# A change to a kernel

A Trainium2 kernel in Tile. Each change is traced through the code before it is run; then its result is given, and at the end why.

## The inputs

From the reference program:

~~~python
D_MODEL = 2048
BATCH = 1
SEQ = 1024
DEPTH = 1
D_MIX = D_MODEL
D_A = D_MIX // 2
CHUNK = 128
A_GROUPS = 8
A_GROUP_W = D_A // A_GROUPS
D_B = D_MIX - D_A
HEAD_DIM = 64
N_Q_HEADS = D_B // HEAD_DIM
N_KV_HEADS = 4
Q_PER_KV = N_Q_HEADS // N_KV_HEADS
D_KV = N_KV_HEADS * HEAD_DIM
WINDOW = 128
BLOCK = WINDOW
ROPE_THETA = 10000.0
NORM_EPS = 1e-5
SPLIT_SIZES = (D_A, D_A, D_A, D_B, D_KV, D_KV, D_B)
D_IN = sum(SPLIT_SIZES)
kernel_name = "hymba_gmlp_swa_sink_adaln"
_first_inputs = setup_inputs
_narrow_inputs = setup_inputs
~~~

The reference program's inputs, by name, type and shape:

~~~text
x: float32 [1, 1024, 2048]
c: float32 [1, 2048]
w_ada: float32 [1, 2048, 6144]
b_ada: float32 [1, 6144]
norm_g: float32 [1, 2048]
w_in: float32 [1, 2048, 5632]
ln_v_g: float32 [1, 1024]
ln_v_b: float32 [1, 1024]
w_spatial: float32 [1, 8, 128, 128]
b_spatial: float32 [1, 8, 128]
sinks: float32 [1, 16]
w_out: float32 [1, 2048, 2048]
w_ada_final: float32 [2048, 4096]
b_ada_final: float32 [4096]
final_norm_g: float32 [2048]
~~~

## The kernel

This version passes the check below. Parts that the changes do not touch are left out, as marked.

~~~python
from collections import deque
from contextlib import ExitStack
import numpy as np
import concourse.bass as bass
import concourse.tile as tile
from concourse import mybir
from concourse._compat import with_exitstack
F32 = mybir.dt.float32
F32R = mybir.dt.float32r
AF = mybir.ActivationFunctionType
ALU = mybir.AluOpType
P = 128
D = 2048
S = 1024
KT = D // P
EPS = 1e-5
# ... lines 17 to 32 stand in the diff
    def __init__(self):
        self.big, self.half, self.of = deque(), deque(), {}
    def add(self, bigs):
        for b in bigs:
            pair = b[:, :512], b[:, 512:]
            self.of[id(b)] = b, pair
            for x, y in (pair, pair[::-1]):
                self.of[id(x)] = b, y
            self.big.append(b)
    def drop(self, bigs):
        gone = {id(b) for b in bigs}
        assert gone <= {id(b) for b in self.big}, len(gone - {id(b) for b in self.big})
        self.big = deque(b for b in self.big if id(b) not in gone)
    def al2(self):
        if not self.big:
            raise MemoryError(f"{len(self.half)} halves left")
        return self.big.popleft()
    def al(self):
        if not self.half:
            self.half.extend(self.of[id(self.al2())][1])
        return self.half.popleft()
    def fr(self, t):
        b, other = self.of[id(t)]
        if b is t:
            self.big.append(t)
        elif any(x is other for x in self.half):
            self.half = deque(x for x in self.half if x is not other)
            self.big.append(b)
        else:
            self.half.append(t)
def two(t):
    return t.rearrange("p (a b) -> p a b", a=2)
@with_exitstack
def hybrid_layer(ctx: ExitStack, tc: tile.TileContext, A, out):
    nc = tc.nc
    sp, act, dve, pool, pe = nc.sync, nc.scalar, nc.vector, nc.gpsimd, nc.tensor
    sb = ctx.enter_context(tc.tile_pool(name="sb", bufs=1))
    psum = ctx.enter_context(tc.tile_pool(name="psum", bufs=1, space=bass.MemoryType.PSUM))
    dram = ctx.enter_context(tc.tile_pool(name="dram", bufs=1, space=bass.MemoryType.DRAM))
    def st(shape, name):
        return sb.tile(shape, F32, tag=name, name=name)
    smalls, turn = {}, {}
    def sm(w, tag, bufs=4, p=P):
        i = turn.get(tag, 0)
        turn[tag] = i + 1
        key = (tag, i % bufs)
        if key not in smalls:
            smalls[key] = st([p, w], f"{tag}_s{i}")
        return smalls[key]
    banks8 = {t: [psum.tile([P, 512], F32, tag=f"{t}{i}", name=f"{t}{i}") for i in range(4)] for t in ("mm", "att")}
    sc_bank, pt_bank, pv_bank = banks8["att"][:2], banks8["att"][2], banks8["att"][3]
    cols = st([P, NCOL], "cols")
    ident = st([P, P], "ident")
    mask = st([P, 256], "mask")
    ones = st([P, P], "ones")
# ... lines 88 to 90 left out
    mhalf = st([P, 8], "mhalf")
    scale_c, shift_c, gate_c, scf_c, shf_c = (st([P, KT], n) for n in ("scale_c", "shift_c", "gate_c", "scf_c", "shf_c"))
    corr = st([P, 16], "corr")
    corr2 = st([P, 8], "corr2")
    rx = st([P, 8], "rx")
    arenas = [Arena(), Arena(), Arena()]
    def lend(stack, kind, name, n):
        p = stack.enter_context(tc.tile_pool(name=f"p_{name}", bufs=1, reuse_waits="tile"))
        made = [p.tile([P, 1024], F32, tag=f"{name}{i}", name=f"{name}{i}") for i in range(n)]
        arenas[kind].add(made)
        return made
    def al2(kind=0):
        return arenas[kind].al2()
    def al(kind=0):
        return arenas[kind].al()
    def fr(*ts):
        for t in ts:
            next(a for a in arenas if id(t) in a.of).fr(t)
    def halves(t):
        return next(a for a in arenas if id(t) in a.of).of[id(t)][1]
    both, front, heads = ExitStack(), ExitStack(), ExitStack()
    lend(both, 2, "w", NW)
    lend(both, 1, "r", NR)
    lend(both, 0, "f", NF)
    front_r = lend(front, 1, "fr", NB - NW - NR - NF)
# ... lines 116 to 128 stand in the diff
        return r
    def split_w(src, on_pool=False):
        hi, lo = al(2), al(2)
        act.activation(R(hi), src, AF.Copy)
        (pool if on_pool else dve).tensor_tensor(R(lo), src, hi, op=ALU.subtract)
        return hi, lo
    def mod_col(kind, kt, dst):
        at = C_B + 16 * ADA[kind] + kt
        prev = cols[:, at:at + 1]
        for hf in range(2):
            t = al2()
            sp.dma_start(out=t, in_=A["ada"][ADA[kind], kt][:, hf * 1024:hf * 1024 + 1024])
            o = dst if hf else sm(1, "pc")
            dve.tensor_tensor_reduce(t, t, cb[hf], scale=1.0, scalar=prev, op0=ALU.mult, op1=ALU.add, accum_out=o)
            prev = o
            fr(t)
            yield
# ... lines 146 to 159 stand in the diff
        act.activation(t, bank[:KT, :P], AF.Copy)
        sp.dma_start(out=rows_d[i], in_=t)
    def load_row(i, pc, t):
        src = rows_d[i].rearrange("k p -> (k p)")[pc * 512:pc * 512 + 512]
        sp.dma_start(out=t, in_=src.partition_broadcast(P))
        return t
    def mm3(o, lh, ll, rh, rl, first, last, on=False):
        pe.matmul(o, lhsT=lh, rhs=rh, start=first, stop=False, skip_group_check=on)
        pe.matmul(o, lhsT=lh, rhs=rl, start=False, stop=False, skip_group_check=on)
        pe.matmul(o, lhsT=ll, rhs=rh, start=False, stop=last, skip_group_check=on)
    def grab(dst, ps):
        with tc.high_priority():
            act.activation(dst, ps, AF.Copy)
    H = {}
    def feature_major(ps, c, W, kt):
        w = slice(c * P, c * P + P)
        mm3(ps, R(W[0])[:, w], R(W[1])[:, w], R(H[kt][0]), R(H[kt][1]), kt == 0, kt == KT - 1)
    def token_major(ps, t, W, kt, w, opens=True, closes=True):
        tk = slice(t * P, t * P + P)
        mm3(ps, R(H[kt][0])[:, tk], R(H[kt][1])[:, tk], R(W[0])[:, w], R(W[1])[:, w],
            opens and kt == 0, closes and kt == KT - 1)
# ... lines 181 to 190 left out
    bg, side = deque(), []
    credit = [0.0, 0.0]
    def soon():
        return tc.high_priority(600)
    def tick():
        credit[0] += credit[1]
        while credit[0] >= 1 and side:
# ... lines 198 to 201 left out
            except StopIteration:
                side.pop(0)
    def drain():
        while side:
            credit[0] = 1
            tick()
    def background(n):
        while n > 0 and bg:
            try:
                next(bg[0])
# ... lines 212 to 224 stand in the diff
                fr(*W)
            if after_kt is not None:
                after_kt(kt)
            tick()
            if bgn and kt % 2:
                background(bgn[kt // 2 % len(bgn)])
        return banks
    def build_h(h, kt, rb):
        x, hi, lo = al(), al(1), al(1)
        sp.dma_start(out=x, in_=A["xT"][h, kt])
        dve.scalar_tensor_tensor(x, x, scale_c[:, kt:kt + 1], rb, op0=ALU.mult, op1=ALU.mult)
        act.activation(x, x, AF.Identity, bias=shift_c[:, kt:kt + 1])
        sp.dma_start(out=h_d[h, kt], in_=x)
        act.activation(R(hi), x, AF.Copy)
        dve.tensor_tensor(R(lo), x, hi, op=ALU.subtract)
        fr(x)
        H[kt] = hi, lo
    def rope(X1, X2, ta, tb, cos, sin):
        dve.tensor_tensor(ta, X1, cos, op=ALU.mult)
        pool.tensor_tensor(tb, X2, sin, op=ALU.mult)
        dve.tensor_tensor(ta, ta, tb, op=ALU.subtract)
# ... lines 246 to 249 left out
        dve.tensor_tensor(R(ta), ta, X1, op=ALU.subtract)
        act.activation(R(tb), X2, AF.Copy)
        dve.tensor_tensor(R(X2), X2, tb, op=ALU.subtract)
# ... lines 253 to 269 left out
    def v_stage(ps):
        for t in range(4):
            src = ps[t // 2][:, (t % 2) * 256:(t % 2) * 256 + 256].rearrange("p (k d) -> p k d", k=4)
# ... lines 273 to 277 left out
    def scores(h, kv, pair, n, Q):
# ... lines 279 to 282 left out
        lo = P if h == 0 and n == 0 else 0
        mk = mask[:, lo:]
        nm, d2, e2, r2 = sm(2, "nm"), sm(2, "d2"), sm(2, "e2"), sm(2, "r2")
        ps = [p[:, 256 * i + lo:256 * i + 256] for i in range(2)]
# ... lines 287 to 340 left out
    def stack(kv, pair):
        Qs[kv, pair] = q_stack(parts[kv], pair)
    done = [0]
    def attention(h):
        units = [(kv, pair, n) for kv in range(4) for pair in range(2) for n in range(4)]
        p, pt = {}, {}
        for s_ in range(len(units) + 3):
            if 0 <= s_ - 2 < len(units):
                pt[s_ - 2] = probs_t(*p.pop(s_ - 2))
            if 0 <= s_ - 3:
                values(*units[s_ - 3], *pt.pop(s_ - 3))
                done[0] = s_ - 2
            if s_ < len(units):
                kv, pair, n = units[s_]
                p[s_] = scores(h, kv, pair, n, Qs[kv, pair])
                if n == 3:
                    fr(*Qs.pop((kv, pair)))
                    if kv < 3:
                        stack(kv + 1, pair)
                if pair == 0 and n == 2 and kv < 3:
                    rope_q(kv + 1)
            yield
    waiting = []
    def z_mul(h, base, zz):
# ... lines 365 to 371 stand in the diff
            z_mul(*waiting.pop(0)[1:])
    def silu_gate(ps, h, base, need):
        zz = [al() for _ in range(4)]
        for c in range(4):
            with tc.high_priority():
                act.activation(zz[c], ps[c], AF.Silu)
        waiting.append((need, h, base, zz))
        settle()
    def prep_spatial(h):
        wsp, rg = al2(), al2()
        if h:
            sp.dma_start(out=wsp, in_=spat_d[0])
            sp.dma_start(out=rg, in_=spat_d[1])
            return wsp, rg
        w3 = wsp.rearrange("p (g t) -> p g t", g=8)
        sp.dma_start(out=w3, in_=A["wsT"])
        sp.dma_start(out=rg, in_=A["bs"].rearrange("g t -> (g t)").partition_broadcast(P))
        dve.tensor_tensor(w3, w3, tril.unsqueeze(1).broadcast_to((P, 8, P)), op=ALU.mult)
# ... lines 390 to 397 left out
        sp.dma_start(out=spat_d[0], in_=wsp)
        sp.dma_start(out=spat_d[1], in_=rg)
# ... lines 400 to 421 left out
    def spatial(h):
        wsp, rg = prep_spatial(h)
        for g in range(8):
# ... lines 425 to 429 left out
            dve.scalar_tensor_tensor(s.rearrange("p (a b) -> p a b", a=4), b.rearrange("p (a b) -> p a b", a=4),
                                     cols[:, C_LG + g:C_LG + g + 1],
                                     rg[:, g * P:g * P + P].unsqueeze(1).broadcast_to((P, 4, P)),
                                     op0=ALU.mult, op1=ALU.add)
            sp.dma_start(out=s_d[h, g], in_=s)
            fr(s)
            if g % 2:
                yield
        fr(wsp, rg)
        for t in range(4):
            fr(*VA.pop(t))
    ops, wts, stale = {}, {}, []
    sets = [banks8["mm"], banks8["att"]]
    def w_load(u, b):
        name, c = u
        wts[b] = [al2() for _ in range(2)]
        for jj in range(2):
            sp.dma_start(out=two(wts[b][jj]), in_=A["ww"][PAIRS.index(name), c, BLOCKS.index(b), jj])
    def w_sums():
        wts["t2"] = [al2() for _ in range(2)]
        for jj in range(2):
# ... lines 451 to 457 stand in the diff
            dve.tensor_tensor(R(lo), wts[w][jj], hi, op=ALU.subtract)
            ah, al_ = ops[op][jj]
# ... lines 460 to 476 stand in the diff
        made = []
# ... lines 478 to 486 stand in the diff
                    dve.tensor_tensor(total, total, t, op=ALU.subtract if b[0] == "-" else ALU.add)
                    fr(t)
            hi, lo = al2(1), al2(1)
            act.activation(R(hi), total, AF.Copy)
            dve.tensor_tensor(R(lo), total, hi, op=ALU.subtract)
# ... lines 492 to 511 stand in the diff
                    final(q, s, t[s])
        def past(q):
            t = [al() for _ in range(4)]
# ... lines 515 to 581 stand in the diff
            w_load(nxt, "22")
# ... lines 583 to 596 stand in the diff
    act.activation(cb[0], cb[0], AF.Silu)
    for q in range(2):
# ... lines 599 to 611 stand in the diff
        tk = slice((T % 4) * P, (T % 4) * P + P)
        mm3(B8[T], R(hi)[:, tk], R(lo)[:, tk], R(W[0]), R(W[1]), kt == 0, kt == KT - 1)
    for kt in range(KT):
        if kt == 2:
            sp.dma_start(out=ident, in_=A["ident"])
        a = scale_c[:, kt:kt + 1]
        for _ in mod_col("scale", kt, a):
            pass
        if kt % 2 == 0:
            wr = chunk(A["win"][GI["va0"], kt // 2])
        dve.tensor_tensor(a, a, cols[:, C_G + kt:C_G + kt + 1], op=ALU.mult)
        for h in range(2):
            x, hi, lo = al(), al(1), al(1)
            sp.dma_start(out=x, in_=A["xT"][h, kt])
# ... lines 626 to 640 stand in the diff
            va_mm(T, kt, W)
        fr(*W)
    def va_out(i):
        for T in range(8):
            v = al()
            if T % 2:
                with tc.high_priority():
                    dve.tensor_copy(v, B8[T])
            else:
                grab(v, B8[T])
# ... lines 651 to 694 stand in the diff
    dve.tensor_scalar(nsnk, snk, -1.0, None, op0=ALU.mult)
    K1.extend(al(1) for _ in range(4))
    K2.extend(al(1) for _ in range(4))
    V.extend(al(1) for _ in range(5))
    kprev.append(al2(1))
    pring.extend(al() for _ in range(3))
    tt.extend(al() for _ in range(4))
    def gate_bg():
        for kt in range(KT):
            yield from mod_col("gate", kt, gate_c[:, kt:kt + 1])
        to_row(0, gate_c, banks8["att"][3])
    def corr_bg():
        to_row(3, shift_c, banks8["att"][3])
        misc = al()
        for pc in range(4):
            load_row(3, pc, misc)
            for c2 in range(4):
                t = al2()
                sp.dma_start(out=t, in_=A["wvaT"][pc, c2])
                for i in range(2):
                    c = 2 * c2 + i
                    acc_ = corr[:, c:c + 1] if pc % 2 else corr2[:, c:c + 1]
                    prev = 0.0 if pc == 0 else (corr2 if pc % 2 else corr)[:, c:c + 1]
                    ti = t[:, 512 * i:512 * i + 512]
                    dve.tensor_tensor_reduce(ti, ti, misc, scale=1.0, scalar=prev,
                                             op0=ALU.mult, op1=ALU.add, accum_out=acc_)
                fr(t)
# ... lines 722 to 735 stand in the diff
        cs[:] = [al(), al()]
        for i, n in enumerate(("cos", "sin")):
            sp.dma_start(out=cs[i], in_=A[n][h])
        kk = [al() for _ in range(4)]
        for kv in range(4):
            YB[kv] = al(), al()
        for i in range(2):
            grab(kk[2 + i], kq["kv"][i])
        def q_grab(ps, kvs):
            for i in range(4):
                grab(YB[kvs[i // 2]][i % 2], ps[i])
        q_grab(kq["q0"], (0, 1))
        kparts = rope(kk[2], kk[3], kk[0], kk[1], *cs)
        k_stack(kparts, 0)
        rope_q(0)
        stack(0, 0)
        v_stage(kq["kv"][2:])
        stack(0, 1)
        for j in range(1, 4):
            k_stack(kparts, j)
        fr(*kk)
        side.append(attention(h))
        def start(kt):
# ... lines 759 to 767 stand in the diff
                background(1)
        ln = norm_v(h)
# ... lines 770 to 776 stand in the diff
        side.append(spatial(h))
        drain()
        fr(*cs)
    bg.append(corr_bg())
# ... lines 781 to 812 stand in the diff
        sp.dma_start(out=m, in_=s_d[h, f])
        pool.tensor_tensor(t, t, m, op=ALU.mult)
        sp.dma_start(out=us_d[h, f], in_=t)
        fr(m, t)
    def z_final(q, s, t):
        h, f = q // 2, 4 * (q % 2) + s
        m = al()
# ... lines 820 to 885 stand in the diff
    from concourse.bass_utils import run_bass_kernel_spmd
    def col(v):
        return np.asarray(v).reshape(-1, P).T
    x = np.asarray(x).reshape(S, D)
    w_ada = np.asarray(w_ada)[0]
    w_fin = np.asarray(w_ada_final)
    b_ada = np.asarray(b_ada)[0]
    b_fin = np.asarray(b_ada_final)
    w_in = np.asarray(w_in)[0]
    w_out = np.asarray(w_out)[0]
    parts = [w_ada[:, D:2 * D], w_ada[:, :D], w_ada[:, 2 * D:], w_fin[:, D:], w_fin[:, :D]]
    biases = [b_ada[D:2 * D], b_ada[:D], b_ada[2 * D:], b_fin[D:], b_fin[:D]]
    ada = np.stack([p.T.reshape(KT, P, D) for p in parts])
    cols = np.concatenate([col(np.asarray(norm_g)[0])] + [col(b) for b in biases]
                          + [col(final_norm_g), col(np.asarray(ln_v_g)[0]), col(np.asarray(ln_v_b)[0])], axis=1)
    u, va, za = w_in[:, :1024], w_in[:, 1024:2048], w_in[:, 2048:3072]
    q, k, v, zb = w_in[:, 3072:4096], w_in[:, 4096:4352], w_in[:, 4352:4608], w_in[:, 4608:]
    qp = q.reshape(D, 4, 4, 2, 32).transpose(0, 1, 3, 2, 4).reshape(D, 1024)
    kp = k.reshape(D, 4, 2, 32).transpose(0, 2, 1, 3).reshape(D, 256)
# ... lines 905 to 915 stand in the diff
    sin = np.tile(np.sin(ang).T, (4, 1)).reshape(P, 2, 512).transpose(1, 0, 2)
    qi, kj = np.arange(P)[:, None], np.arange(256)[None, :]
    rel = qi + P - kj
    ok = (rel >= 0) & (rel < P)
    mask = np.where(ok, 0.0, NEG).astype(np.float32)
    arrays = {
        "xT": x.T.reshape(KT, P, 2, 512).transpose(2, 0, 1, 3),
        "xn": x.reshape(8, P, D),
        "c": np.asarray(c).reshape(D),
        "ada": ada,
        "cols": cols,
# ... lines 927 to 932 stand in the diff
        "cos": cos, "sin": sin, "mask": mask,
        "ident": np.eye(P, dtype=np.float32),
        "tril": np.triu(np.ones((P, P), np.float32)),
    }
    arrays = {n: np.ascontiguousarray(a) for n, a in arrays.items()}
    nc = bacc.Bacc("TRN2", target_bir_lowering=False, num_devices=1, dynamic_dma_scratch_size=1024)
    A = {n: nc.dram_tensor(n, a.shape, mybir.dt.from_np(a.dtype), kind="ExternalInput").ap() for n, a in arrays.items()}
    out = nc.dram_tensor("out", (8, P, D), F32, kind="ExternalOutput").ap()
    with tile.TileContext(nc) as tc:
        hybrid_layer(tc, A, out)
    r = run_bass_kernel_spmd(nc, [arrays], core_ids=[0])
    return r.results[0]["out"].reshape(1, S, D)
~~~

## The check

Each version is built for the chip and then run in the instruction-level simulator with its race detector on. The run must end, and the outputs must be finite and agree with the reference within bounds. A version can fail by a data race, a semaphore race, a deadlock, NaN or inf, wrong values, a read of memory that it has not written, or a refusal by the build. The simulator fills memory that was never written with NaN and refuses most reads of bytes that still belong to an earlier tile. Tile gives a tile its slot at its first write; tiles of one tag take their slots in the order in which the code first writes them, while other ready work may be reordered; a deadlock over slots is found when the kernel is built.

## Change 1, to the kernel above

~~~diff
--- before.py
+++ after.py
@@ -17,16 +17,16 @@
 NEG = -1e30
 NB = 53
 NW, NR, NF = 3, 28, 18
+NO, NT, NY = 28, 4, 7
 GROUPS = ["kv", "q0", "q1", "va0", "va1", "zb0", "zb1"]
 GI = {g: i for i, g in enumerate(GROUPS)}
-PAIRS = ["u", "za", "o0", "o1"]
+PAIRS = ["u", "za"]
 BLOCKS = ["11", "21", "12", "22"]
 ADA = {"scale": 0, "shift": 1, "gate": 2, "scale_f": 3, "shift_f": 4}
 C_G, C_B, C_FG, C_LG, C_LB, NCOL = 0, 16, 96, 112, 120, 128
-ROWS = {
-    "h": [([0, 1, 2, 3], [8, 9, 10, 11]), ([4, 5, 6, 7], [12, 13, 14, 15])],
-    "y": [([8, 9, 10, 11], [12, 13, 14, 15]), ([0, 1, 2, 3], [4, 5, 6, 7])],
-}
+ROWS = [([0, 1, 2, 3], [8, 9, 10, 11]), ([4, 5, 6, 7], [12, 13, 14, 15])]
+O_KTS = list(range(8, KT)) + list(range(8))
+LAG = 4
 def R(t):
     return t.bitcast(F32R)
 class Arena:
@@ -116,13 +116,17 @@
     cb = [al2(), al2()]
     rows_d = dram.tile([5, KT, P], F32, name="rows_d")
     h_d = dram.tile([2, KT, P, 512], F32, name="h_d")
-    y_d = dram.tile([2, KT, P, 512], F32, name="y_d")
+    y_d = dram.tile([2, 8, P, 512], F32, name="y_d")
+    wlo_d = dram.tile([len(GROUPS), KT, P, 512], F32, name="wlo_d")
+    sum_d = dram.tile([2, 2, P, 1024], F32, name="sum_d")
     v_d = dram.tile([8, 2, P, 512], F32, name="v_d")
     s_d = dram.tile([2, 8, P, 512], F32, name="s_d")
     us_d = dram.tile([2, 8, P, 512], F32, name="us_d")
-    part_d = dram.tile([4, 4, 4, P, 512], F32, name="part_d")
+    part_d = dram.tile([2, 5, 4, P, 512], F32, name="part_d")
+    cb_d = dram.tile([2, P, 1024], F32, name="cb_d")
+    rx_d = dram.tile([2, 4, P], F32, name="rx_d")
     spat_d = dram.tile([2, P, 1024], F32, name="spat_d")
-    x1_d = dram.tile([8, 2, P, 512], F32, name="x1_d")
+    x1_d = dram.tile([8, 4, P, 512], F32, name="x1_d")
     def chunk(src):
         r = al2()
         sp.dma_start(out=two(r), in_=src)
@@ -146,14 +150,6 @@
     def rstd_cols(dst, ss, n):
         dve.tensor_scalar(ss, ss, 1.0 / n, EPS, op0=ALU.mult, op1=ALU.add)
         pool.tensor_tensor(dst, ss, mhalf[:, :dst.shape[1]], op=ALU.pow)
-    def spread(cols_, b, dst):
-        dg = al()
-        for t in range(4):
-            dve.tensor_scalar(dg[:, t * P:t * P + P], ident, cols_[:, t:t + 1], None, op0=ALU.mult)
-        for t in range(4):
-            pe.matmul(b[:, t * P:t * P + P], lhsT=ones, rhs=dg[:, t * P:t * P + P], start=True, stop=True)
-        act.activation(dst, b, AF.Copy)
-        fr(dg)
     def to_row(i, c, bank):
         pe.transpose(bank[:KT, :P], c, ident)
         t = sm(P, "row", bufs=1, p=KT)
@@ -212,13 +208,20 @@
                 n -= 1
             except StopIteration:
                 bg.popleft()
-    def project(gs, tags, bgn=None, after_kt=None, pool_lo=()):
+    def project(h, gs, tags, bgn=None, after_kt=None, pool_lo=()):
         banks = {g: banks8[t] for g, t in zip(gs, tags)}
         for kt in range(KT):
             for g in gs:
                 if kt % 2 == 0:
                     H[g] = chunk(A["win"][GI[g], kt // 2])
-                W = split_w(halves(H[g])[kt % 2], on_pool=g in pool_lo)
+                src = halves(H[g])[kt % 2]
+                if h:
+                    W = al(2), al(2)
+                    act.activation(R(W[0]), src, AF.Copy)
+                    sp.dma_start(out=W[1], in_=wlo_d[GI[g], kt])
+                else:
+                    W = split_w(src, on_pool=g in pool_lo)
+                    sp.dma_start(out=wlo_d[GI[g], kt], in_=W[1])
                 if kt % 2:
                     fr(H.pop(g))
                 kt_step(g, banks[g], W, kt)
@@ -365,7 +368,7 @@
         for c in range(4):
             y = YB[base + c // 2][c % 2]
             pool.tensor_tensor(y, y, zz[c], op=ALU.mult)
-            sp.dma_start(out=y_d[h, 8 + 2 * base + c], in_=y)
+            sp.dma_start(out=y_d[h, 2 * base + c], in_=y)
             fr(zz[c], y)
     def settle():
         while waiting and done[0] >= waiting[0][0]:
@@ -451,7 +454,7 @@
             t3, t2 = wts["12"][jj], wts["t2"][jj]
             pool.tensor_tensor(t3, wts["22"][jj], t3, op=ALU.subtract)
             pool.tensor_tensor(t2, t3, wts["11"][jj], op=ALU.add)
-    def product(op, w, bank, feature, refill, first):
+    def product(op, w, bank, refill, first):
         for jj in range(2):
             hi, lo = al2(2), al2(2)
             act.activation(R(hi), wts[w][jj], AF.Copy)
@@ -460,17 +463,24 @@
             for i in range(2):
                 for s in range(4):
                     n, m = slice(512 * i, 512 * i + 512), slice(512 * i + s * P, 512 * i + s * P + P)
-                    x, y = ((hi, lo), (ah, al_)) if feature else ((ah, al_), (hi, lo))
-                    mm3(bank[s], R(x[0])[:, m], R(x[1])[:, m], R(y[0])[:, n], R(y[1])[:, n],
+                    mm3(bank[s], R(hi)[:, m], R(lo)[:, m], R(ah)[:, n], R(al_)[:, n],
                         first and jj + i == 0, jj + i == 2, not first)
             fr(hi, lo)
         while stale:
-            op_make(*stale.pop())
-        if refill:
-            stale.append((op, *refill))
-    SUMS = {"11": ["11"], "s2": ["21", "22", "-11"], "12": ["12"], "s3": ["11", "-21"], "s1": ["21", "22"], "22": ["22"],
-            "s4": ["12", "11", "-21", "-22"]}
-    def op_make(name, src, kind, c):
+            refill_(*stale.pop())
+        if refill is not None:
+            stale.append((op, refill))
+    def refill_(op, c):
+        if c == 1:
+            op_make(op, 1)
+            return
+        for t in ops.pop(op):
+            fr(*t)
+        for kt in load_y.pop(0):
+            y_make(kt)
+    SUMS = {"11": ["11"], "s2": ["21", "22", "=0", "-11", "=1"], "12": ["12"], "s3": ["11", "-21"], "s1": ["+0"], "22": ["22"],
+            "s4": ["12", "-1"]}
+    def op_make(name, c):
         if name in ops:
             for t in ops.pop(name):
                 fr(*t)
@@ -478,9 +488,15 @@
         for jj in range(2):
             total = None
             for b in SUMS[name]:
+                if b[0] == "=":
+                    sp.dma_start(out=sum_d[int(b[1]), jj], in_=total)
+                    continue
                 t = al2()
-                rows_ = ROWS[kind][c][int(b[-1]) - 1]
-                sp.dma_start(out=two(t), in_=src[int(b[-2]) - 1, rows_[2 * jj]:rows_[2 * jj] + 2].rearrange("k p t -> p k t"))
+                if len(b) > 1 and b[-2] in "+-":
+                    sp.dma_start(out=t, in_=sum_d[int(b[-1]), jj])
+                else:
+                    rows_ = ROWS[c][int(b[-1]) - 1]
+                    sp.dma_start(out=two(t), in_=h_d[int(b[-2]) - 1, rows_[2 * jj]:rows_[2 * jj] + 2].rearrange("k p t -> p k t"))
                 if total is None:
                     total = t
                 else:
@@ -492,20 +508,24 @@
             fr(total)
             made.append((hi, lo))
         ops[name] = made
-    def unit(u, k, nxt, refill=None, final=None, hook=None):
+    def unit(u, k, nxt, refill=None, final=None):
         name, c = u
-        feature = name in ("u", "za")
         g = PAIRS.index(name)
         X, Y = sets[k % 2], sets[1 - k % 2]
         def evac(fn):
             with tc.high_priority():
                 for s in range(4):
                     fn(s)
-        def add(o, bank, t):
-            evac(lambda s: dve.tensor_tensor(o[s], bank[s], t[s], op=ALU.add))
+        def copy(bank):
+            t = [al() for _ in range(4)]
+            evac(lambda s: act.activation(t[s], bank[s], AF.Copy))
+            return t
+        def add(t, bank):
+            evac(lambda s: dve.tensor_tensor(t[s], bank[s], t[s], op=ALU.add))
+            return t
         def leave(q, t):
             for s in range(4):
-                if final is None:
+                if c == 0:
                     sp.dma_start(out=part_d[g, q, s], in_=t[s])
                     fr(t[s])
                 else:
@@ -515,67 +535,54 @@
             for s in range(4):
                 sp.dma_start(out=t[s], in_=part_d[g, q, s])
             return t
-        def hk(i):
-            if hook is not None:
-                hook(i)
+        def plus(t, p):
+            for s in range(4):
+                dve.tensor_tensor(t[s], t[s], p[s], op=ALU.add)
+            return t
         w_load(u, "21")
-        product("11", "11", X, feature, refill, True)
-        p1 = [al() for _ in range(4)]
-        evac(lambda s: act.activation(p1[s], X[s], AF.Copy))
+        p1 = past(4) if c else None
+        product("11", "11", X, refill, True)
+        if c:
+            add(p1, X)
+        else:
+            leave(4, copy(X))
         for jj in range(2):
             pool.tensor_tensor(wts["11"][jj], wts["22"][jj], wts["t2"][jj], op=ALU.subtract)
         if c:
-            u2, u3, c21 = past(1), past(3), past(2)
-            for t in (u2, u3, c21):
-                for s in range(4):
-                    pool.tensor_tensor(t[s], t[s], p1[s], op=ALU.add)
+            c12 = plus(past(1), p1)
+            c22 = plus(past(3), p1)
+        product("s2", "t2", Y, refill, True)
+        if c:
+            add(c12, Y)
+            c21 = plus(past(2), p1)
             fr(*p1)
             c11 = past(0)
-        hk(0)
-        product("s2", "t2", Y, feature, refill, True)
-        if c == 0:
-            u2 = [al() for _ in range(4)]
-            add(u2, Y, p1)
         else:
-            add(u2, Y, u2)
-        hk(1)
-        product("12", "21", X, feature, refill, False)
-        if c == 0:
-            c11 = [al() for _ in range(4)]
-            evac(lambda s: act.activation(c11[s], X[s], AF.Copy))
-        else:
-            add(c11, X, c11)
-        leave(0, c11)
+            c12 = copy(Y)
+        product("12", "21", X, refill, False)
+        leave(0, add(c11, X) if c else copy(X))
         for jj in range(2):
             pool.tensor_tensor(wts["21"][jj], wts["21"][jj], wts["t2"][jj], op=ALU.subtract)
         fr(*wts.pop("t2"))
-        hk(2)
-        product("s3", "12", Y, feature, refill, False)
-        if c == 0:
-            u3 = [al() for _ in range(4)]
-            add(u3, Y, p1)
+        product("s3", "12", Y, refill, False)
+        if c:
+            add(c22, Y)
         else:
-            add(u3, Y, u3)
+            c22 = copy(Y)
         fr(*wts.pop("12"))
         w11 = wts.pop("11")
         if nxt:
             w_load(nxt, "11")
         n11 = wts.pop("11", None)
         wts["11"] = w11
-        hk(3)
-        product("s1", "11", X, feature, refill, True)
-        add(u3, X, u3)
-        leave(3, u3)
+        product("s1", "11", X, refill, True)
+        leave(3, add(c22, X))
         fr(*wts.pop("11"))
         if nxt:
             wts["11"] = n11
             w_load(nxt, "12")
-        hk(4)
-        product("22", "21", Y, feature, refill, False)
-        if c == 0:
-            c21 = p1
-        add(c21, Y, c21)
-        leave(2, c21)
+        product("22", "21", Y, refill, False)
+        leave(2, add(c21, Y) if c else copy(Y))
         fr(*wts.pop("21"))
         w22 = wts.pop("22")
         if nxt:
@@ -583,14 +590,11 @@
             w_sums()
         n22 = wts.pop("22", None)
         wts["22"] = w22
-        hk(5)
-        product("s4", "22", X, feature, refill, False)
-        add(u2, X, u2)
-        leave(1, u2)
+        product("s4", "22", X, refill, False)
+        leave(1, add(c12, X))
         fr(*wts.pop("22"))
         if nxt:
             wts["22"] = n22
-        hk(6)
     pool.memset(ones, 1.0)
     sp.dma_start(out=cb[1][:1, :], in_=A["c"][1024:].unsqueeze(0))
     act.dma_start(out=cb[0], in_=A["c"][:1024].partition_broadcast(P))
@@ -599,13 +603,14 @@
         w = slice(512 * q, 512 * q + 512)
         pe.matmul(banks8["att"][2 + q], lhsT=ones[:1, :], rhs=cb[1][:1, w], start=True, stop=True)
         act.activation(cb[1][:, w], banks8["att"][2 + q], AF.Silu)
+    for i in range(2):
+        sp.dma_start(out=cb_d[i], in_=cb[i])
     dve.memset(mhalf, -0.5)
     sp.dma_start(out=cols, in_=A["cols"])
     dve.tensor_scalar(cols[:, C_B:C_B + 16], cols[:, C_B:C_B + 16], 1.0, None, op0=ALU.add)
     dve.tensor_scalar(cols[:, C_B + 48:C_B + 64], cols[:, C_B + 48:C_B + 64], 1.0, None, op0=ALU.add)
     B8 = banks8["mm"] + banks8["att"]
     XA = {}
-    acc = [al(), al()]
     rb = [al(), al()]
     def va_mm(T, kt, W):
         hi, lo = XA[T // 4, kt]
@@ -626,15 +631,8 @@
             act.activation(R(hi), x, AF.Copy, scale=a)
             dve.scalar_tensor_tensor(R(lo), x, a, hi, op0=ALU.mult, op1=ALU.subtract)
             XA[h, kt] = hi, lo
-            if kt == 0:
-                act.activation(acc[h], x, AF.Square)
-            else:
-                q = al()
-                act.activation(q, x, AF.Square)
-                pool.tensor_tensor(acc[h], acc[h], q, op=ALU.add)
-                fr(q)
             fr(x)
-        W = split_w(halves(wr)[kt % 2], on_pool=True)
+        W = split_w(halves(wr)[kt % 2])
         if kt % 2:
             fr(wr)
         for T in range(8):
@@ -651,44 +649,43 @@
             sp.dma_start(out=v_d[T, i], in_=v)
             fr(v)
     va_out(0)
-    with tc.high_priority():
-        b = B8[0]
+    v8 = st([P, 16], "v8")
+    def squares(T):
+        for i in range(2):
+            t = al2()
+            sp.dma_start(out=t, in_=A["xn"][T][:, 1024 * i:1024 * i + 1024])
+            act.activation(t, t, AF.Square, accum_out=v8[:, 8 * i + T:8 * i + T + 1])
+            fr(t)
+    va1 = {}
+    for kt in range(KT):
+        for _ in mod_col("shift", kt, shift_c[:, kt:kt + 1]):
+            pass
+        if kt % 2 == 0:
+            wr = chunk(A["win"][GI["va1"], kt // 2])
+        W = split_w(halves(wr)[kt % 2])
+        if kt % 2:
+            fr(wr)
         for T in range(8):
-            pe.matmul(b[:, T:T + 1], lhsT=acc[T // 4][:, (T % 4) * P:(T % 4) * P + P], rhs=ones[:, :1], start=True, stop=True)
-        v8 = sm(8, "v8", bufs=1)
-        dve.tensor_scalar(v8, b[:, :8], 1.0 / D, EPS, op0=ALU.mult, op1=ALU.add)
-        pool.tensor_tensor(rx, v8, mhalf, op=ALU.pow)
-    fr(*acc)
-    va1 = {}
-    order = [(kt, T) for kt in range(2) for T in range(2, 8)] + ["spread"] + [(kt, T) for kt in range(2) for T in range(2)]
-    order += [(kt, T) for kt in range(2, KT) for T in range(8)]
-    left = {kt: 8 for kt in range(KT)}
-    for step in order:
-        if step == "spread":
+            va_mm(T, kt, W)
+        fr(*W, *XA.pop((0, kt)), *XA.pop((1, kt)))
+        if kt < 4:
+            squares(2 * kt)
+            squares(2 * kt + 1)
+        if kt == 4:
+            dve.tensor_tensor(v8[:, :8], v8[:, :8], v8[:, 8:], op=ALU.add)
+            dve.tensor_scalar(v8[:, :8], v8[:, :8], 1.0 / D, EPS, op0=ALU.mult, op1=ALU.add)
+            pool.tensor_tensor(rx, v8[:, :8], mhalf, op=ALU.pow)
             for h in range(2):
-                spread(rx[:, 4 * h:4 * h + 4], B8[h], rb[h])
-            continue
-        kt, T = step
-        if kt not in va1:
-            for _ in mod_col("shift", kt, shift_c[:, kt:kt + 1]):
-                pass
-            if kt % 2 == 0:
-                wr = chunk(A["win"][GI["va1"], kt // 2])
-            va1[kt] = split_w(halves(wr)[kt % 2], on_pool=True)
-            if kt % 2:
-                fr(wr)
-        va_mm(T, kt, va1[kt])
-        left[kt] -= 1
-        if not left[kt]:
-            fr(*va1[kt], *XA.pop((0, kt)), *XA.pop((1, kt)))
-            if kt > 0:
-                for k in ([0, 1] if kt == 1 else [kt]):
-                    build_h(0, k, rb[0])
+                sp.dma_start(out=rx_d[h].rearrange("t p -> p t"), in_=rx[:, 4 * h:4 * h + 4])
+                sp.dma_start(out=rb[h], in_=rx_d[h].rearrange("t p -> (t p)").partition_broadcast(P))
+        if kt >= 6:
+            for k in {6: [0], 7: [1]}.get(kt, [2 * (kt - 8) + 2, 2 * (kt - 8) + 3] if kt < 15 else []):
+                build_h(0, k, rb[0])
     va_out(1)
     arenas[1].drop(front_r)
     front.close()
     lend(heads, 0, "hf", NB - NW - NR - NF)
-    kq = project(["kv", "q0"], ["att", "mm"], pool_lo=("q0",))
+    kq = project(0, ["kv", "q0"], ["att", "mm"], pool_lo=("q0",))
     sp.dma_start(out=tril, in_=A["tril"])
     sp.dma_start(out=mask, in_=A["mask"])
     sp.dma_start(out=snk, in_=A["sinks"].partition_broadcast(P))
@@ -722,14 +719,11 @@
                 yield
         fr(misc)
         to_row(4, corr, banks8["att"][3])
-    def final_bg():
+    def scf_bg():
         for kt in range(KT):
             yield from mod_col("scale_f", kt, scf_c[:, kt:kt + 1])
         dve.tensor_tensor(scf_c, scf_c, cols[:, C_FG:C_FG + 16], op=ALU.mult)
         to_row(1, scf_c, banks8["att"][3])
-        for kt in range(KT):
-            yield from mod_col("shift_f", kt, shf_c[:, kt:kt + 1])
-        to_row(2, shf_c, banks8["att"][3])
     dve.memset(corr, 0.0)
     def half(h, kq):
         done[0], credit[0], credit[1] = 0, 0.0, 0.0
@@ -759,9 +753,9 @@
             if kt == 4:
                 credit[0], credit[1] = 0.0, 0.88
         bgn = (1,)
-        q1 = project(["q1"], ["mm"], bgn=bgn, after_kt=start, pool_lo=("q1",))["q1"]
+        q1 = project(h, ["q1"], ["mm"], bgn=bgn, after_kt=start, pool_lo=("q1",))["q1"]
         q_grab(q1, (2, 3))
-        ps = project(["zb0"], ["mm"], bgn=bgn, pool_lo=("zb0",))["zb0"]
+        ps = project(h, ["zb0"], ["mm"], bgn=bgn, pool_lo=("zb0",))["zb0"]
         silu_gate(ps, h, 0, 16)
         if h == 0:
             while len(bg) > 1:
@@ -770,7 +764,9 @@
         def last(kt):
             fr(*H.pop(kt))
             next(ln, None)
-        ps = project(["zb1"], ["mm"], bgn=bgn, after_kt=last, pool_lo=("zb1",))["zb1"]
+            if h == 0:
+                build_h(1, kt, rb[1])
+        ps = project(h, ["zb1"], ["mm"], bgn=bgn, after_kt=last, pool_lo=("zb1",))["zb1"]
         for _ in ln:
             pass
         silu_gate(ps, h, 2, 32)
@@ -781,32 +777,36 @@
     bg.append(gate_bg())
     half(0, kq)
     background(1000)
-    for kt in range(KT):
-        build_h(1, kt, rb[1])
     fr(*rb)
     for j in range(4):
         act.activation(R(kprev[0][:, P * j:P * j + P]), K1[j][:, 384:], AF.Copy)
         act.activation(R(kprev[0][:, 512 + P * j:512 + P * j + P]), K2[j][:, 384:], AF.Copy)
     V[0], V[4] = V[4], V[0]
-    bg.append(final_bg())
-    kq = project(["q0"], ["mm"], bgn=(1,), pool_lo=("q0",))
-    kq.update(project(["kv"], ["att"], bgn=(1,)))
+    bg.append(scf_bg())
+    kq = project(1, ["q0"], ["mm"], bgn=(1,))
+    kq.update(project(1, ["kv"], ["att"], bgn=(1,)))
     half(1, kq)
     background(1000)
     fr(*cb, *K1, *K2, *V, *kprev, *pring, *tt)
     heads.close()
     both.close()
     arenas[:] = [Arena(), Arena(), Arena()]
-    last_ = ctx.enter_context(ExitStack())
-    lend(last_, 2, "t", 4)
-    lend(last_, 1, "o", 28)
-    lend(last_, 0, "g", NB - 32)
-    UNITS = [("u", 0), ("za", 0), ("u", 1), ("za", 1), ("o0", 0), ("o1", 0), ("o0", 1), ("o1", 1)]
-    for b in ("11", "12", "22"):
-        w_load(UNITS[0], b)
-    w_sums()
-    for n in SUMS:
-        op_make(n, h_d, "h", 0)
+    keep, last_ = ctx.enter_context(ExitStack()), ctx.enter_context(ExitStack())
+    lend(keep, 1, "o", NO)
+    lend(last_, 2, "t", NT)
+    lend(last_, 0, "g", NB - NO - NT)
+    yy, load_y = {}, [[8], [9], [10, 11], [], [12, 13], [14, 15], []]
+    def y_split(kt, h, t):
+        hi, lo = al(1), al(1)
+        act.activation(R(hi), t, AF.Copy)
+        dve.tensor_tensor(R(lo), t, hi, op=ALU.subtract)
+        fr(t)
+        yy[kt, h] = hi, lo
+    def y_make(kt):
+        for h in range(2):
+            t = al()
+            sp.dma_start(out=t, in_=y_d[h, kt - 8])
+            y_split(kt, h, t)
     def u_final(q, s, t):
         h, f = q // 2, 4 * (q % 2) + s
         m = al()
@@ -820,66 +820,123 @@
         sp.dma_start(out=m, in_=us_d[h, f])
         act.activation(t, t, AF.Silu)
         pool.tensor_tensor(t, t, m, op=ALU.mult)
-        sp.dma_start(out=y_d[h, f], in_=t)
-        fr(m, t)
+        fr(m)
+        if q in (1, 2):
+            sp.dma_start(out=us_d[h, f], in_=t)
+            fr(t)
+            late.append((f, h))
+        else:
+            y_split(f, h, t)
+    late = []
+    UNITS = [("u", 0), ("za", 0), ("u", 1), ("za", 1)]
+    w_load(UNITS[0], "11")
+    op_make("11", 0)
+    for b in ("12", "22"):
+        w_load(UNITS[0], b)
+    w_sums()
+    for n in list(SUMS)[1:]:
+        op_make(n, 0)
+    for k, u in enumerate(UNITS):
+        unit(u, k, UNITS[k + 1] if k < 3 else None, {1: 1, 3: 2}.get(k), {2: u_final, 3: z_final}.get(k))
+    refill_(*stale.pop())
+    last_.close()
+    for a in (0, 2):
+        arenas[a] = Arena()
+    flow = ctx.enter_context(ExitStack())
+    lend(flow, 1, "y", 32 - NO)
+    lend(flow, 2, "v", NY)
+    lend(flow, 0, "x", NB - 32 - NY)
+    for f, h in late:
+        t = al()
+        sp.dma_start(out=t, in_=us_d[h, f])
+        y_split(f, h, t)
     ssq = st([P, 32], "ssq")
     rows, kept = {}, {}
-    def o_final(g):
-        def final(q, s, t):
-            T, c = 4 * (q // 2) + s, 2 * g + q % 2
-            x = al()
-            sp.dma_start(out=x, in_=A["xn"][T][:, 512 * c:512 * c + 512])
-            dve.tensor_tensor(t, t, rows["g", q % 2], op=ALU.mult)
-            pool.tensor_tensor(t, t, x, op=ALU.add)
-            act.activation(x, t, AF.Square, accum_out=ssq[:, 4 * T + c:4 * T + c + 1])
-            dve.tensor_tensor(t, t, rows["a", q % 2], op=ALU.mult)
-            fr(x)
-            if g == 0:
-                sp.dma_start(out=x1_d[T, q % 2], in_=t)
-                fr(t)
-            else:
-                kept[T, c] = t
-                if q in (1, 2):
-                    finish(T)
-        return final
+    cb[:] = [al2(), al2()]
+    for i in range(2):
+        sp.dma_start(out=cb[i], in_=cb_d[i])
+    def shf_bg():
+        for kt in range(KT):
+            yield from mod_col("shift_f", kt, shf_c[:, kt:kt + 1])
+        fr(*cb)
+    def o_final(T, g):
+        t, x = al(), al()
+        sp.dma_start(out=x, in_=A["xn"][T][:, 512 * g:512 * g + 512])
+        with tc.high_priority():
+            dve.tensor_tensor(t, B8[T], rows["g", g], op=ALU.mult)
+        (dve if g == 3 else pool).tensor_tensor(t, t, x, op=ALU.add)
+        act.activation(x, t, AF.Square, accum_out=ssq[:, 4 * T + g:4 * T + g + 1])
+        dve.tensor_tensor(t, t, rows["a", g], op=ALU.mult)
+        fr(x)
+        if g < 2:
+            sp.dma_start(out=x1_d[T, g], in_=t)
+            fr(t)
+        else:
+            kept[T, g] = t
     def finish(T):
         v, r = sm(1, "fv"), sm(1, "frs")
         dve.reduce_sum(v, ssq[:, 4 * T:4 * T + 4], axis=mybir.AxisListType.X)
         rstd_cols(r, v, D)
-        for c in range(4):
-            if c < 2:
+        for g in (0, 1, 2, 3):
+            if g < 2:
                 t = al()
-                sp.dma_start(out=t, in_=x1_d[T, c])
+                sp.dma_start(out=t, in_=x1_d[T, g])
             else:
-                t = kept.pop((T, c))
-            if c == 3:
+                t = kept.pop((T, g))
+            if g == 2:
                 act.activation(t, t, AF.Copy, scale=r)
-                pool.tensor_tensor(t, t, rows["b", c], op=ALU.add)
+                pool.tensor_tensor(t, t, rows["b", g], op=ALU.add)
             else:
-                dve.scalar_tensor_tensor(t, t, r, rows["b", c], op0=ALU.mult, op1=ALU.add)
-            sp.dma_start(out=out[T][:, 512 * c:512 * c + 512], in_=t)
+                dve.scalar_tensor_tensor(t, t, r, rows["b", g], op0=ALU.mult, op1=ALU.add)
+            sp.dma_start(out=out[T][:, 512 * g:512 * g + 512], in_=t)
             fr(t)
-    def o_hook(g):
-        def hook(i):
-            if i == 0:
-                for q in range(2):
-                    for n, row in (("g", 0), ("a", 1)):
-                        rows[n, q] = load_row(row, 2 * g + q, al())
-            if i == 4 and g:
+    wo, wr = {}, None
+    bg.append(shf_bg())
+    steps = [(g, i) for g in range(4) for i in range(KT)]
+    def o_mm(T, g, i):
+        tk = slice((T % 4) * P, (T % 4) * P + P)
+        hi, lo = yy[O_KTS[i], T // 4]
+        mm3(B8[T], R(hi)[:, tk], R(lo)[:, tk], R(wo[g, i][0]), R(wo[g, i][1]), i == 0, i == KT - 1)
+    def o_done(h, g):
+        for T in range(4 * h, 4 * h + 4):
+            o_final(T, g)
+            if g == 3:
+                finish(T)
+        if h and g < 3:
+            fr(rows.pop(("g", g)), rows.pop(("a", g)))
+    for k in range(len(steps)):
+        g, i = steps[k]
+        if i == 0:
+            rows["g", g] = load_row(0, g, al())
+            rows["a", g] = load_row(1, g, al())
+        if i % 2 == 0:
+            wr = chunk(A["wo"][g, O_KTS[i] // 2])
+        wo[g, i] = split_w(halves(wr)[i % 2])
+        if i % 2:
+            fr(wr)
+        for T in range(4):
+            o_mm(T, g, i)
+        if i == KT - 1:
+            if g == 3:
+                background(1000)
+                to_row(2, shf_c, banks8["mm"][0])
                 for c in range(4):
                     rows["b", c] = load_row(2, c, al())
-            if i == 6:
-                for q in range(2):
-                    for n in "ga":
-                        fr(rows.pop((n, q)))
-        return hook
-    for k, u in enumerate(UNITS):
-        name, c = u
-        nxt = UNITS[k + 1] if k + 1 < len(UNITS) else None
-        refill = {1: (h_d, "h", 1), 3: (y_d, "y", 0), 5: (y_d, "y", 1)}.get(k)
-        final = {("u", 1): u_final, ("za", 1): z_final, ("o0", 1): o_final(0), ("o1", 1): o_final(1)}.get(u)
-        hook = o_hook(int(name[1])) if u in (("o0", 1), ("o1", 1)) else None
-        unit(u, k, nxt, refill, final, hook)
+            o_done(0, g)
+        if k >= LAG and k < len(steps) - 1:
+            p = steps[k - LAG]
+            for T in range(4, 8):
+                o_mm(T, *p)
+            fr(*wo.pop(p))
+            if p[1] == KT - 1:
+                o_done(1, p[0])
+        background(1)
+    rest = steps[len(steps) - 1 - LAG:]
+    for T in range(4, 8):
+        for p in rest:
+            o_mm(T, *p)
+        o_final(T, 3)
+        finish(T)
 def kernel(x, c, w_ada, b_ada, norm_g, w_in, ln_v_g, ln_v_b, w_spatial, b_spatial,
            sinks, w_out, w_ada_final, b_ada_final, final_norm_g):
     import concourse.bacc as bacc
@@ -905,11 +962,12 @@
     blocks = {"kv": np.concatenate([kp, v], 1), "q0": qp[:, :512], "q1": qp[:, 512:],
               "va0": va[:, :512], "va1": va[:, 512:], "zb0": zb[:, :512], "zb1": zb[:, 512:]}
     win = np.stack([blocks[g].reshape(8, 2, P, 512).transpose(0, 2, 1, 3) for g in GROUPS])
-    def paired(w, kind):
+    def paired(w):
         t = w.reshape(KT, P, 2, 512)
-        return np.stack([np.stack([t[ROWS[kind][c][int(b[0]) - 1], :, int(b[1]) - 1].reshape(2, 2, P, 512).transpose(0, 2, 1, 3)
+        return np.stack([np.stack([t[ROWS[c][int(b[0]) - 1], :, int(b[1]) - 1].reshape(2, 2, P, 512).transpose(0, 2, 1, 3)
                                    for b in BLOCKS]) for c in range(2)])
-    ww = np.stack([paired(u, "h"), paired(za, "h"), paired(w_out[:, :1024], "y"), paired(w_out[:, 1024:], "y")])
+    ww = np.stack([paired(u), paired(za)])
+    wo = w_out.reshape(8, 2, P, 4, 512).transpose(3, 0, 2, 1, 4)
     inv = (np.float32(10000.0) ** (-np.arange(0, 64, 2, dtype=np.float32) / np.float32(64))).astype(np.float32)
     ang = (np.arange(S, dtype=np.float32)[:, None] * inv[None, :]).astype(np.float32)
     cos = np.tile(np.cos(ang).T, (4, 1)).reshape(P, 2, 512).transpose(1, 0, 2)
@@ -927,6 +985,7 @@
         "wvaT": va.T.reshape(4, 2, P, 4, 512).transpose(3, 0, 2, 1, 4).reshape(4, 4, P, 1024),
         "win": win,
         "ww": ww,
+        "wo": wo,
         "wsT": np.asarray(w_spatial)[0].transpose(2, 0, 1),
         "bs": np.asarray(b_spatial)[0],
         "sinks": np.asarray(sinks)[0],
~~~

### Trace

1. The hunks in order, without judgement.
 - Constants: NO, NT, NY, LAG, O_KTS; PAIRS cut to two; ROWS flattened.
 - DRAM: y_d shrinks; wlo_d, sum_d, cb_d, rx_d are new; part_d is [2,5,4,...]; x1_d widens.
 - `spread` goes. `project` takes h and reloads W[1] from wlo_d in half 1.
 - `product`, `refill_`, SUMS, `op_make`, `unit`: partial products are stored without p1, and sums are kept in sum_d.
 - Start: cb is stored to cb_d; acc is gone; `squares` fills v8 [P,16]; rx goes through rx_d into rb. The va1 loop is rewritten and build_h(0, k) follows a new schedule.
 - Half 0: build_h(1, kt) moves into `last`; `scf_bg` replaces `final_bg`.
 - Tail: arenas "o", "t", "g", then "y", "v", "x"; y_split, y_make, late; the output projection over B8.
 - Host: ww shrinks, wo is added.

2. DRAM indices. `leave(4, copy(X))` runs only for c == 0 and part_d has five q slots. z_mul writes `y_d[h, 2 * base + c]` with base 0 or 2 and c 0..3, so 0..7; y_make reads `kt - 8` for kt 8..15, also 0..7. wlo_d is written in half 0 for kv, q0, q1, zb0 and zb1, the five groups read in half 1. These indices close.

3. W[1] in half 1 is written by a plain F32 DMA and read through R(). The stored bytes came from a write through R(lo), so the values are already rounded. Whether the builder insists on an F32R producer is not shown, and the Trainium skill does not say. This stays open at a low weight.

4. SUMS. "s2" forms 21+22, stores it as sum 0, subtracts 11, stores that as sum 1. "s1" is "+0", giving 21+22. "s4" is 12 - (21+22-11), equal to the old 12+11-21-22. The parse `b[-2] in "+-"` takes "+0" and "-1" but not "-11", whose b[-2] is "1". Both refill order and the initial loop make s2 before s1 and s4. The algebra closes.

5. `unit`. With c = 0 the stores are p1, c11 = X, c12 = s2 + X, c22 = Y + X and c21 = Y, the last three without p1. With c = 1, `add(p1, X)` totals p1 over both halves of the contraction and `plus` adds it once to c12, c22 and c21. c11 takes X, which already holds products 11 and 12. The old sums result.

6. Arena 1 in the tail. Seven ops of four bigs fill NO = 28. In unit 3 the free count goes: after stale 11, +4 -2 = 2; after s2, 4; leave(0) takes 4, so 0; after 12, +4 -4 = 0; after s3, 4; leave(3) takes 4, so 0; s1 and 22 each balance; the last refill gives 4. `late` has 8 entries, 16 halves, 8 bigs: 4 free and 4 lent as "y". It fits exactly, and q in 0..3 covers each (f, h) once.

7. Arena 1 at the start. XA takes one big per (h, kt): r0, r1 for kt 0, up to the four front tiles for kt 14 and 15. In the va1 loop `fr(*W, *XA.pop((0, kt)), *XA.pop((1, kt)))` returns two bigs a trip. build_h takes 16 bigs from the left of the deque, r0 to r15, so `arenas[1].drop(front_r)` finds the front tiles free. Question: does the schedule also respect what build_h reads? That is the next step.

8. build_h reads `scale_c[:, kt:kt + 1]`, rb, and `bias=shift_c[:, kt:kt + 1]`. scale_c is complete after the first loop. rb is loaded at kt == 4, before the first build at kt 6. shift_c has its columns written one at a time at the top of each trip:
 `for _ in mod_col("shift", kt, shift_c[:, kt:kt + 1]):`
 The builds in the same trip are `{6: [0], 7: [1]}.get(kt, [2 * (kt - 8) + 2, 2 * (kt - 8) + 3] if kt < 15 else [])`.
 Trips by hand:
 - kt 6: builds 0, columns 0..6 are written.
 - kt 8: builds 2, 3, columns 0..8 are written.
 - kt 12: builds 10, 11, columns 0..12 are written.
 - kt 13: builds 12, 13, columns 0..13 are written.
 - kt 14: builds 14, 15, columns 0..14 are written.
 - kt 15: builds nothing; column 15 is written here.
 So build_h(0, 15) is issued in trip 14, one trip before the instruction that writes its bias.

9. Is column 15 of shift_c written earlier by anything else? shift_c is an st tile with its own tag in the bufs=1 pool. The printed writers are the mod_col calls for "shift", found only in this loop. mod_col writes only `o = dst if hf else sm(1, "pc")`, one column. The memsets printed are on ones, mhalf and corr. Some left-out lines are declarations and helpers, and none shown points to a fill of shift_c. The removed loop ran mod_col for kt on first meeting kt and then build_h for that same kt, so it held the order that is now lost.

10. Can scheduling rescue it? Tile orders accesses by program order: the read comes first in the code and the write of column 15 in trip 15 becomes a write after a read. The write must therefore wait for the ACTIVATE, and no schedule puts it first. `act.activation(x, x, AF.Identity, bias=shift_c[:, 15:16])` reads bytes that nobody has written. The Trainium skill gives `func(scale * in + bias)` for an ACTIVATE, so the fill value in the bias, if the read were let through, would spread to all 512 columns of x, then to h_d[0, 15] and H[15].

11. Remaining places, briefly.
 - build_h(1, kt) in `last` comes after every shift column is written, and after H[kt] is freed.
 - The o loop lags token tiles 4..7 by LAG steps; the remainder `steps[len(steps) - 1 - LAG:]` is steps 59..63, and the loop covers p up to 62 - 4 = 58. No step is missed or doubled.
 - Row "g" for group g is freed in o_done(1, g) four steps later, and for g = 3 it is kept for the tail.
 - wo holds at most about five pairs of halves, 5 bigs of NY = 7.
 - shf_c is read by to_row after `background(1000)` has drained shf_bg, so that order holds.

12. Weighing. The F32 DMA into an F32R operand is only a possible refusal. The read of shift_c column 15 in trip 14 is certain on every schedule. Forecast: the run fails at a read of never-written memory, whose NaN fill would otherwise travel through H[15] into every `project` call of half 0. Forecast: the run fails at a read of never-written memory, whose NaN fill would otherwise travel through H[15] into every projection of half 0.

Verdict before the run: it reads memory that it has not written, or goes out of bounds (chance of passing: 4 in 100).

### Result

The version read memory that it had not written, or went out of bounds.

~~~text
RuntimeError: Attempt to read data for sbuf tensor shift_c_80 (id: 15) accessed memory that's uninitialized
~~~

## Trying a fix

Steps 8 to 10 of the trace found this fault: the tensor `shift_c_80` is `shift_c`, read at column 15 by `build_h(0, 15)` in trip 14. The patch builds 14 in trip 14 and 15 in trip 15. A separate overwrite of `B8[0]` by `to_row(2, ...)` before `o_done(0, 3)` is mended too.

~~~diff
--- before.py
+++ after.py
@@ -680,5 +680,5 @@
                 sp.dma_start(out=rb[h], in_=rx_d[h].rearrange("t p -> (t p)").partition_broadcast(P))
         if kt >= 6:
-            for k in {6: [0], 7: [1]}.get(kt, [2 * (kt - 8) + 2, 2 * (kt - 8) + 3] if kt < 15 else []):
+            for k in {6: [0], 7: [1], 14: [14], 15: [15]}.get(kt, [2 * (kt - 8) + 2, 2 * (kt - 8) + 3]):
                 build_h(0, k, rb[0])
     va_out(1)
@@ -918,10 +918,10 @@
             o_mm(T, g, i)
         if i == KT - 1:
-            if g == 3:
+            o_done(0, g)
+            if g == 2:
                 background(1000)
                 to_row(2, shf_c, banks8["mm"][0])
                 for c in range(4):
                     rows["b", c] = load_row(2, c, al())
-            o_done(0, g)
         if k >= LAG and k < len(steps) - 1:
             p = steps[k - LAG]
~~~

Every build now follows the write of its shift column, and the sixteen builds still take r0 to r15, so the drop of `front_r` holds. The final shift row is made after group 2 has left `B8[0]` and before group 3 opens it. Its four halves live through group 3, with at most nine of the fourteen "x" tiles in use. The main risk is another fault that the early stop hid in the long rewritten tail. Chance of passing: 82 in 100.

The patched version passed the check.

The pass confirms that the two moves together leave no unwritten read and no wrong value in the simulator; the patched version was not run on a chip. It cures the fault. The `to_row` hunk was not tested alone, so that overwrite is not proven by a run. Given up: build 15 comes one trip later, and the four `rows["b", c]` halves are held through group 3.

## Why change 1 failed

Tile keeps the program order of a read and a later write of the same bytes, so the write has to stand first in the code. The old loop ensured this by calling `mod_col` for a kt before that kt's build. A chip would be harmed: by the Trainium skill's ScalarE page, bias enters `func(scale * in + bias)`, so stale bytes would shift the last 128 features of half 0.

The second fault, not shown by a run, falls under the same rule: `B8` is `banks8["mm"] + banks8["att"]`, so a transpose issued before `o_done(0, g)` replaces finished sums that `o_final` has yet to read. After `o_done(0, 2)` that bank is evacuated, and group 3 has not opened it.

The trace in hindsight. Steps 8 to 10 decided it, and they hold. Step 11 is incomplete: it checked that `shf_c` is drained before `to_row`, but not that `banks8["mm"][0]` is `B8[0]`, still holding the group-3 sums; the patched version moves that call. Step 3's doubt about the F32 reload of `W[1]` settles as no build refusal, since the run reached the simulator, and the patched version keeps that reload and passes. Step 9 allowed for left-out lines when it found no other writer; the message confirms that there was none before the read.

To carry over. When builds are rescheduled inside the loop that produces their per-index constants, compare the largest index read with the last index written in every trip, the final ones included. When a helper borrows a PSUM bank, check that the bank's sums were evacuated first.
